# A change to a kernel

A Trainium2 kernel in Tile for eight cores. Each change is traced through the code before it is run; then its result is given, and at the end why.

## The inputs

From the reference program:

~~~python
D_MODEL = 1024
BATCH = 1
SEQ = 1024
DEPTH = 1
ATTN_HEADS = 8
ATTN_HEAD_DIM = 64
ATTN_V_DIM = 2 * ATTN_HEAD_DIM
ATTN_WIDTH = ATTN_HEADS * 2 * ATTN_HEAD_DIM
Q_BLOCK = 128
CONV_WIDTH = 512
CONV_K = 3
POOL_WINDOWS = (2, 4, 8, 16)
POOL_GROUP = 128
POOL_WIDTH = POOL_GROUP * len(POOL_WINDOWS)
N_BRANCH = 3
D_FF = -(-8 * D_MODEL // (3 * 256)) * 256
EPS = 1e-6
OFF_Q = 0
OFF_K = OFF_Q + ATTN_WIDTH
OFF_V = OFF_K + ATTN_WIDTH
OFF_CB = OFF_V + ATTN_WIDTH
OFF_CC = OFF_CB + CONV_WIDTH
OFF_CH = OFF_CC + CONV_WIDTH
OFF_POOL = OFF_CH + CONV_WIDTH
OFF_GATE = OFF_POOL + POOL_WIDTH
IN_COLS = OFF_GATE + N_BRANCH * D_MODEL
kernel_name = "hybrid_diffattn_conv_pool_gated"
_drawn_inputs = setup_float32
def setup_float32(seed: int = 0) -> dict:
    key = jax.random.key(0)
    ks = jax.random.split(key, 24)
    f32 = jnp.float32
    nrm = lambda k, shape, fan_in: jax.random.normal(k, shape, f32) * fan_in ** -0.5
    gain = lambda k, shape: 1.0 + 0.02 * jax.random.normal(k, shape, f32)
    L, D = DEPTH, D_MODEL
    return {
        "x": jax.random.normal(ks[0], (BATCH, SEQ, D), f32),
        "g_pre_mix": gain(ks[1], (L, D)),
        "w_in": nrm(ks[2], (L, D, IN_COLS), D),
        "b_gate": 0.02 * jax.random.normal(ks[3], (L, N_BRANCH * D), f32),
        "lambda_q1": 0.1 * jax.random.normal(ks[4], (L, ATTN_HEAD_DIM), f32),
        "lambda_k1": 0.1 * jax.random.normal(ks[5], (L, ATTN_HEAD_DIM), f32),
        "lambda_q2": 0.1 * jax.random.normal(ks[6], (L, ATTN_HEAD_DIM), f32),
        "lambda_k2": 0.1 * jax.random.normal(ks[7], (L, ATTN_HEAD_DIM), f32),
        "subln_g": gain(ks[8], (L, ATTN_V_DIM)),
        "w_attn_proj": nrm(ks[9], (L, ATTN_WIDTH, D), ATTN_WIDTH),
        "conv_w": nrm(ks[10], (L, CONV_K, CONV_WIDTH), CONV_K),
        "w_conv_proj": nrm(ks[11], (L, CONV_WIDTH, D), CONV_WIDTH),
        "pool_w": nrm(ks[12], (L, len(POOL_WINDOWS), POOL_GROUP, POOL_GROUP), POOL_GROUP),
        "pool_scale": 1.0 + 0.1 * jax.random.normal(ks[13], (L, POOL_WIDTH), f32),
        "w_pool_proj": nrm(ks[14], (L, POOL_WIDTH, D), POOL_WIDTH),
        "w_out": nrm(ks[15], (L, D, D), D),
        "g_post_mix": gain(ks[16], (L, D)),
        "g_pre_ffn": gain(ks[17], (L, D)),
        "w_gate_up": nrm(ks[18], (L, D, 2 * D_FF), D),
        "w_down": nrm(ks[19], (L, D_FF, D), D_FF),
        "g_post_ffn": gain(ks[20], (L, D)),
    }
def setup_float32(seed=0):
    import zlib
    import numpy as np
    out = dict(_drawn_inputs(seed))
    spreads = {}
    factors = {'b_gate': 8.0,
     'lambda_k1': 4.161,
     'lambda_q2': 4.429,
     'subln_g': 6.254,
     'g_post_mix': 3.472,
     'g_pre_ffn': 3.462,
     'g_post_ffn': 18.538,
     'pool_scale': 2.692}
    for name, (base, spread) in spreads.items():
        noise = np.random.default_rng([zlib.crc32(name.encode()), seed]).standard_normal(out[name].shape)
        drawn = base * np.exp(spread * noise) if base else spread * noise
        out[name] = __import__('jax').numpy.asarray(drawn.astype(out[name].dtype))
    for name, factor in factors.items():
        out[name] = (out[name] * factor).astype(out[name].dtype)
    return out
def setup_inputs():
    return {k: jnp.asarray(v).astype(jnp.bfloat16) for k, v in setup_float32(0).items()}
~~~

## The kernel

This version passes the check below. Parts that the changes do not touch are left out, as marked.

~~~python
import numpy as np
from concourse import mybir
import concourse.bass as bass
from concourse.libnrt import PhysicalAddress, get_dma_mask_from_physical, logical_to_physical_core_id
BF = mybir.dt.bfloat16
F32 = mybir.dt.float32
AF = mybir.ActivationFunctionType
ALU = mybir.AluOpType
AX = mybir.AxisListType
ET = mybir.EngineType
G8 = [list(range(8))]
EPS = 1e-6
NEG = -30000.0
OFF_Q, OFF_K, OFF_V = 0, 1024, 2048
OFF_CB, OFF_CC, OFF_CH, OFF_POOL, OFF_GATE = 3072, 3584, 4096, 4608, 5120
DFF = 2816
KB = 1024
PIECES = ((0, 384), (384, 256), (640, 256), (896, 128))
def input_shard_spec():
    return {}
def _bands():
    bf = mybir.dt.np(BF)
    t = np.zeros((8, 128, 8, 128), np.float64)
    a = np.arange(128)
    dist = a[None, :] - a[:, None]
    for r in range(8):
        w = 2 ** (r // 2 + 1)
# ... lines 28 to 32 left out
        t[r, :, 5] = (dist + 128 < w) / w
        first = ((dist >= 0) & (dist < w)) / np.minimum(a + 1, w)[None, :] - (dist == 0)
        t[r, :, 6] = first.astype(bf).astype(np.float64)
        t[r, :, 7] = first - t[r, :, 6]
    return t.astype(bf)
def kernel(tc, ins, outs):
    nc = tc.nc
    out = outs[0]
    sync, act, dve, pool, pe = nc.sync, nc.scalar, nc.vector, nc.gpsimd, nc.tensor
    btab = nc.inline_tensor(_bands(), name="band_table")
    w_in = ins["w_in"][0]
    x_in = ins["x"][0]
    pid = sync.partition_id()
    with (
        tc.sbuf_pool(name="big", bufs=1) as big,
        tc.sbuf_pool(name="mix", bufs=1) as mix,
        tc.sbuf_pool(name="con", bufs=1) as con,
        tc.sbuf_pool(name="tmp", bufs=2) as tmp,
        tc.psum_pool(name="ps", bufs=1) as psp,
        tc.manual_schedule(),
    ):
        def bt(shape, dt, name, off):
            return big.tile(shape, dt, name=name, offset=off)
        def mt(shape, dt, name, off, **kw):
            return mix.tile(shape, dt, name=name, offset=off, **kw)
        def ps1(shape=(128, 512), dt=F32):
            return psp.tile(list(shape), dt, name="b1", tag="b1", bufs=4)
        def pso(dt=F32):
            return ps1((128, 128), dt)[:]
        def ps2():
            return psp.tile([128, 1024], F32, name="b2", tag="b2", bufs=2)
        xsh = [bt([128, 4, 1024], BF, f"xs{h}", 8 * h * KB) for h in range(2)]
        xs = lambda i: xsh[i // 4][:, i % 4, :]
        xT = bt([128, 8, 1024], BF, "xT", 16 * KB)
        wi = bt([128, 8, 1024], BF, "wi", 32 * KB)
        wap = bt([128, 8, 1024], BF, "wap", 48 * KB)
        wcp = bt([128, 4, 1024], BF, "wcp", 64 * KB)
        wpp = bt([128, 4, 1024], BF, "wpp", 72 * KB)
        wo = bt([128, 8, 1024], BF, "wo", 80 * KB)
        guf = [bt([128, 8, 2, 512], BF, f"gu{b}", (96 + 16 * b) * KB) for b in range(3)]
        T = 144
        def ld_x(i):
            sync.dma_start(out=xs(i), in_=x_in[i * 128:(i + 1) * 128, :])
        def ld_w(dst0, n, src0, mul):
            sync.dma_start(
                out=wi[:, :, dst0:dst0 + n],
                in_=w_in[:, bass.ds(pid * mul + src0, n)].rearrange("(k p) n -> p k n", p=128),
            )
        quad = con.tile([128, 128], F32, name="quad")
        rows = con.tile([32, 128], BF, name="rows")
        R_GPRE, R_GFFN, R_PSC, R_BG, R_SUB, R_LAM = 0, 8, 16, 20, 23, 24
        zero = con.tile([128, 128], BF, name="zero")
        dve.memset(zero[:], 0.0)
        pool.memset(rows[:], 0.0)
        ident = con.tile([128, 128], BF, name="ident")
        maskn = con.tile([128, 128], BF, name="maskn")
        pool.memset(ident[:], 0.0)
        pool.affine_select(out=ident[:], in_=ident[:], compare_op=ALU.not_equal, fill=1.0,
                           base=0, pattern=[[-1, 128]], channel_multiplier=1)
        ones = con.tile([128, 128], F32, name="ones")
        pool.memset(ones[:], 1.0)
        pool.memset(maskn[:], 0.0)
        pool.affine_select(out=maskn[:], in_=maskn[:], compare_op=ALU.is_ge, fill=NEG,
                           base=0, pattern=[[-1, 128]], channel_multiplier=1)
        mhalf = con.tile([128, 1], F32, name="mhalf")
        pool.memset(mhalf[:], -0.5)
        epst = con.tile([128, 1], F32, name="epst")
        pool.memset(epst[:], EPS)
        pool.memset(quad[:], 0.0)
        for k in range(-3, 4):
            pool.affine_select(out=quad[:], in_=quad[:], compare_op=ALU.not_equal, fill=1.0,
                               base=32 * k, pattern=[[-1, 128]], channel_multiplier=1)
        identS = con.tile([128, 128], BF, name="identS")
        maskS = con.tile([128, 128], BF, name="maskS")
        pool.memset(identS[:], 0.0)
        pool.memset(maskS[:], 0.0)
        for k in (64, -64):
            pool.affine_select(out=identS[:], in_=identS[:], compare_op=ALU.not_equal, fill=1.0,
                               base=k, pattern=[[-1, 128]], channel_multiplier=1)
        for h in range(2):
            r = slice(64 * h, 64 * h + 64)
            pool.affine_select(out=maskS[r, :], in_=maskS[r, :], compare_op=ALU.is_ge, fill=NEG,
                               base=0 if h else 64, pattern=[[-1, 128]], channel_multiplier=1)
        def row(r, src, n=1, w=128):
            sync.dma_start(out=rows[r:r + n, 0:w], in_=src)
        vec = lambda nm: ins[nm][0].rearrange("(c p) -> c p", p=128)
        ld_x(0)
        row(R_GPRE, vec("g_pre_mix"), 8)
        for i in range(1, 4):
            ld_x(i)
        ld_w(0, 128, OFF_Q, 128)
        ld_w(128, 128, OFF_K, 128)
        row(R_SUB, ins["subln_g"][0:1, :])
        row(R_BG, ins["b_gate"][0].rearrange("(c p) -> c p", p=1024)[:, bass.ds(pid * 128, 128)], 3)
        ld_w(256, 128, OFF_V, 128)
        row(R_LAM, ins["lambda_q1"][0:1, :], 1, 64)
        row(R_LAM + 1, ins["lambda_k1"][0:1, :], 1, 64)
        ld_x(4)
        row(R_LAM + 2, ins["lambda_q2"][0:1, :], 1, 64)
        row(R_LAM + 3, ins["lambda_k2"][0:1, :], 1, 64)
        ld_x(5)
        row(R_PSC, vec("pool_scale"), 4)
        row(R_GFFN, vec("g_pre_ffn"), 8)
        ld_x(6)
        ld_w(384, 64, OFF_CB, 64)
        ld_w(448, 64, OFF_POOL, 64)
        ld_w(512, 64, OFF_CC, 64)
        ld_w(576, 64, OFF_CH, 64)
        ld_x(7)
        cwb = con.tile([128, 3, 64], BF, name="cwb")
        sync.dma_start(out=cwb[:], in_=ins["conv_w"][0:1, :, bass.ds(pid * 64, 64)].to_broadcast([128, 3, 64]))
        for b in (1, 2, 0):
            ld_w(640 + 128 * b, 128, OFF_GATE + 1024 * b, 128)
        bands = mt([128, 8, 128], BF, "bands", 23 * KB)
        sync.dma_start(out=bands[:], in_=btab[bass.ds(pid, 1), :, :, :].rearrange("o p a b -> (o p) a b"))
        xown = con.tile([128, 1024], BF, name="xown")
        gpm = con.tile([128, 1024], BF, name="gpm")
        gpf = con.tile([128, 256], BF, name="gpf")
        poolw = mt([128, 4, 128], BF, "poolw", 25 * KB)
        sync.dma_start(out=xown[:], in_=x_in[bass.ds(pid * 128, 128), :])
        sync.dma_start(out=poolw[:], in_=ins["pool_w"][0].rearrange("g c d -> c g d"))
        sync.dma_start(out=wcp[:], in_=ins["w_conv_proj"][0].rearrange("(k p) n -> p k n", p=128))
        sync.dma_start(out=wpp[:], in_=ins["w_pool_proj"][0].rearrange("(k p) n -> p k n", p=128))
        for nm_, t_ in (("w_attn_proj", wap), ("w_out", wo)):
            for hf_ in range(2):
                sync.dma_start(out=t_[:, hf_ * 4:(hf_ + 1) * 4, :],
                               in_=ins[nm_][0][hf_ * 512:(hf_ + 1) * 512, :].rearrange("(k p) n -> p k n", p=128))
        sync.dma_start(out=gpm[:], in_=ins["g_post_mix"][0:1, :].to_broadcast([128, 1024]))
        for q in range(4):
            sync.dma_start(out=gpf[q * 32:(q + 1) * 32, :], in_=ins["g_post_ffn"][0:1, q * 256:(q + 1) * 256].to_broadcast([32, 256]))
        wgu = ins["w_gate_up"][0]
        def ld_gu(t, b, us=(0, 1), ks=((0, 8),)):
            n = min(512, DFF - b * 512)
            for u in us:
                for k0, k1 in ks:
                    sync.dma_start(out=t[:, k0:k1, u, :n],
                                   in_=wgu[k0 * 128:k1 * 128, u * DFF + b * 512:u * DFF + b * 512 + n].rearrange("(k p) n -> p k n", p=128))
        ld_gu(guf[0], 0)
        def rstd_of(dst, ss):
            pool.tensor_scalar(out=dst, in0=ss, scalar1=EPS, scalar2=None, op0=ALU.add)
            pool.tensor_tensor(out=dst, in0=dst, in1=mhalf[:].to_broadcast(list(dst.shape)), op=ALU.pow)
        cols = con.tile([128, 32], F32, name="cols")
        gpre = cols[:, R_GPRE:R_GPRE + 8]
        gffn = cols[:, R_GFFN:R_GFFN + 8]
        psc = cols[:, R_PSC:R_PSC + 4]
        bgh = con.tile([128, 3], F32, name="bgh")
        subs = con.tile([128, 1], F32, name="subs")
        nlam = con.tile([128, 1], F32, name="nlam")
        gprec = con.tile([128, 8], F32, name="gprec")
        def warm(cnt, one=False):
            p = ps1() if one else ps2()
            for n in range(cnt):
                pe.matmul(p[:, 0:128], zero[:], zero[:], start=True, stop=True)
        def small_g():
            p = psp.tile([128, 2048], BF, name="b2", tag="b2", bufs=2)
            pe.transpose(p[:, 0:8], rows[0:8, :], ident[0:8, 0:8])
            dve.tensor_copy(out=gprec[:], in_=p[:, 0:8])
        lp = con.tile([64, 2], F32, name="lp")
        def small_rest():
            p = ps1((128, 32), BF)
            pe.transpose(p[:], rows[:], ident[0:32, 0:32])
            dve.tensor_copy(out=cols[:], in_=p[:])
            for j in range(2):
                pool.tensor_tensor(out=lp[:, j:j + 1], in0=cols[0:64, R_LAM + 2 * j:R_LAM + 2 * j + 1],
                                   in1=cols[0:64, R_LAM + 2 * j + 1:R_LAM + 2 * j + 2], op=ALU.mult)
        def small_lam():
            p = ps1((128, 2))
            pe.matmul(p[:], ones[0:64, :], lp[:], start=True, stop=True)
            lexp = con.tile([128, 2], F32, name="lexp")
            act.activation(out=lexp[:], in_=p[:], func=AF.Exp)
            dve.scalar_tensor_tensor(out=nlam[:], in0=lexp[:, 1:2], scalar=-0.2, in1=lexp[:, 0:1], op0=ALU.add, op1=ALU.subtract)
            dve.tensor_scalar(out=subs[:], in0=cols[:, R_SUB:R_SUB + 1], scalar1=0.8, scalar2=None, op0=ALU.mult)
            dve.tensor_scalar(out=bgh[:], in0=cols[:, R_BG:R_BG + 3], scalar1=0.5, scalar2=None, op0=ALU.mult)
        xss = con.tile([128, 8], F32, name="xss")
        xr = con.tile([128, 8], F32, name="xr")
        xs3b = con.tile([128, 1], F32, name="xs3b")
        Rb = bt([128, 512], F32, "Rb", 4 * KB)
        dg = bt([128, 8, 128], BF, "dg", 6 * KB)
        xhl = con.tile([128, 8], F32, name="xhl")
        xhb = con.tile([128, 4], BF, name="xhb")
        onesb = con.tile([128, 128], BF, name="onesb")
        pool.memset(onesb[:], 1.0)
        def junk_of(eng, w=1024):
            n = "ja" if eng is act else "jd"
            return tmp.tile([128, 1024], BF, name=n, tag=n, bufs=1)[:, :w]
        def sq(i, eng):
            junk = junk_of(eng)
            if eng is act:
                act.activation(out=junk, in_=xs(i), func=AF.Square, scale=1.0 / 32, accum_out=xss[:, i:i + 1])
            else:
                dve.scalar_tensor_tensor(out=junk, in0=xs(i), scalar=1.0 / 1024, in1=xs(i),
                                         op0=ALU.mult, op1=ALU.mult, accum_out=xss[:, i:i + 1])
        def rs4(h):
            s = slice(4 * h, 4 * h + 4)
            rstd_of(xr[:, s], xss[:, s])
        def xfirst():
            pts = [ps1((128, 1024), BF) for _ in range(4)]
            for i in range(4):
                for c in range(8):
                    pe.transpose(pts[c // 2][:, (c % 2) * 512 + i * 128:(c % 2) * 512 + (i + 1) * 128], xs(i)[:, c * 128:(c + 1) * 128], ident[:])
                if i < 3:
                    sq(i, dve if i % 2 else act)
            hv = slice(0, 512), slice(512, 1024)
            act.activation(out=junk_of(act, 512), in_=xs(3)[:, hv[0]], func=AF.Square, scale=1.0 / 32, accum_out=xss[:, 3:4])
            dve.scalar_tensor_tensor(out=junk_of(dve, 512), in0=xs(3)[:, hv[1]], scalar=1.0 / 1024, in1=xs(3)[:, hv[1]],
                                     op0=ALU.mult, op1=ALU.mult, accum_out=xs3b[:])
            pool.tensor_tensor(out=xss[:, 3:4], in0=xss[:, 3:4], in1=xs3b[:], op=ALU.add)
            rs4(0)
            for c in (0, 4, 1, 5, 2, 6, 3, 7):
                src = pts[c // 2][:, (c % 2) * 512:(c % 2) * 512 + 512]
                if c < 4:
                    dve.tensor_scalar(out=xT[:, c, 0:512], in0=src, scalar1=gprec[:, c:c + 1], scalar2=None, op0=ALU.mult)
                else:
                    act.activation(out=xT[:, c, 0:512], in_=src, func=AF.Copy, scale=gprec[:, c:c + 1])
        def rmm():
            dve.tensor_copy(out=xhb[:], in_=xr[:, 0:4])
            for i in range(4):
                dve.tensor_scalar(out=dg[:, i, :], in0=ident[:], scalar1=xr[:, i:i + 1], scalar2=None, op0=ALU.mult)
            dve.tensor_tensor(out=xhl[:, 0:4], in0=xr[:, 0:4], in1=xhb[:], op=ALU.subtract)
            for i in range(4):
                dve.tensor_scalar(out=dg[:, 4 + i, :], in0=ident[:], scalar1=xhl[:, i:i + 1], scalar2=None, op0=ALU.mult)
            p = ps1()
            for i in range(2):
                pe.matmul(p[:], onesb[:], dg[:, 4 * i:4 * i + 4, :].rearrange("p a b -> p (a b)"), start=(i == 0), stop=(i == 1))
            act.copy(out=Rb[:], in_=p[:])
        def xnorm1():
            rs4(1)
        def xscale1():
            act.activation(out=xs(7), in_=xs(7), func=AF.Copy, scale=xr[:, 7:8])
            for i in range(4, 7):
                dve.tensor_scalar(out=xs(i), in0=xs(i), scalar1=xr[:, i:i + 1], scalar2=None, op0=ALU.mult)
        def xtrans1(c0, c1):
            for c in range(c0, c1, 2):
                pt = ps1((128, 1024), BF) if c < 6 else psp.tile([128, 2048], BF, name="b2", tag="b2", bufs=2)
                for cc_ in range(2):
                    for j in range(4):
                        pe.transpose(pt[:, (4 * cc_ + j) * 128:(4 * cc_ + j + 1) * 128], xsh[1][:, j, (c + cc_) * 128:(c + cc_ + 1) * 128], ident[:])
                for cc_ in range(2):
                    d = xT[:, c + cc_, 512:1024]
                    sr = pt[:, cc_ * 512:(cc_ + 1) * 512]
                    if c % 4 == 0:
                        dve.tensor_scalar(out=d, in0=sr, scalar1=gprec[:, c + cc_:c + cc_ + 1], scalar2=None, op0=ALU.mult)
                    else:
                        act.activation(out=d, in_=sr, func=AF.Copy, scale=gprec[:, c + cc_:c + cc_ + 1])
        qT = bt([128, 1024], BF, "qT", (T + 0) * KB)
        kT = bt([128, 1024], BF, "kT", (T + 2) * KB)
        V = bt([128, 8, 128], BF, "V", (T + 4) * KB)
        def proj_T(col, h, two=False):
            p = ps2()[:, 0:512] if two else ps1()
            for n, k in enumerate((0, 4, 1, 5, 2, 6, 3, 7)):
                pe.matmul(p[:], wi[:, k, col:col + 128], xT[:, k, h * 512:(h + 1) * 512], start=(n == 0), stop=(n == 7))
            return p
        def qk(h, col, dst):
            p = proj_T(col, h)
            d = dst[:, h * 512:(h + 1) * 512]
            if h == 0:
                return lambda: dve.scalar_tensor_tensor(out=d, in0=p[:], scalar=1.0 if col else 0.125, in1=Rb[:], op0=ALU.mult, op1=ALU.mult)
            if col:
                dve.tensor_copy(out=d, in_=p[:])
            else:
                act.activation(out=d, in_=p[:], func=AF.Copy, scale=0.125)
        def v_(h):
            p = ps1()
            for j in range(4):
                s = 4 * h + j
                for k in range(8):
                    pe.matmul(p[:, j * 128:(j + 1) * 128], xT[:, k, s * 128:(s + 1) * 128], wi[:, k, 256:384],
                              start=(k == 0), stop=(k == 7))
            if h:
                act.copy(out=V[:, 4:8, :], in_=p[:].rearrange("p (a b) -> p a b", a=4))
                return
            def evac():
                for j in range(4):
                    act.activation(out=V[:, j, :], in_=p[:, j * 128:(j + 1) * 128], func=AF.Copy, scale=xr[:, j:j + 1])
            return evac
        GP = bt([128, 8, 128], BF, "GP", 0)
        Uc = bt([128, 8, 64], F32, "Uc", 2 * KB)
        UW = bt([128, 3, 8, 64], BF, "UW", 8 * KB)
        cps = bt([128, 8, 128], BF, "cps", 11 * KB)
        ucs = []
        def uc():
            for f in ucs:
                f()
            ucs.clear()
        def cp(h, b, two=False, late=False):
            p = ps2()[:, 0:512] if two else ps1()
            for j in range(2):
                s = 4 * h + 2 * b + j
                for k in range(8):
                    pe.matmul(p[:, j * 256:(j + 1) * 256], xT[:, k, s * 128:(s + 1) * 128], wi[:, k, 384:640],
                              start=(k == 0), stop=(k == 7))
            hc = tmp.tile([128, 2, 64], F32, name="hc")
            s0 = 4 * h + 2 * b
            pv = p[:].rearrange("p (a b) -> p a b", a=2)
            if h:
                act.copy(out=GP[:, s0:s0 + 2, :], in_=pv[:, :, 0:128])
                act.copy(out=hc[:], in_=pv[:, :, 192:256])
                dve.tensor_tensor(out=Uc[:, s0:s0 + 2, :], in0=pv[:, :, 128:192], in1=hc[:], op=ALU.mult)
            else:
                for j in range(2):
                    r = xr[:, s0 + j:s0 + j + 1]
                    act.activation(out=GP[:, s0 + j, :], in_=pv[:, j, 0:128], func=AF.Copy, scale=r)
                    act.activation(out=hc[:, j, :], in_=pv[:, j, 192:256], func=AF.Copy, scale=r)
                def umul():
                    for j in range(2):
                        r = xr[:, s0 + j:s0 + j + 1]
                        dve.scalar_tensor_tensor(out=Uc[:, s0 + j, :], in0=pv[:, j, 128:192], scalar=r, in1=hc[:, j, :],
                                                 op0=ALU.mult, op1=ALU.mult)
                ucs.append(umul)
                if not late:
                    uc()
        def taps(*js):
            for j in js:
                pool.tensor_tensor(out=UW[:, j], in0=Uc[:], in1=cwb[:, j:j + 1, :].to_broadcast([128, 8, 64]), op=ALU.mult)
        def convpool(mid):
            f = lambda t: t.rearrange("p a b -> p (a b)")
            p = ps1()
            pe.matmul(p[:, 0:64], bands[:, 6, :], GP[:, 0, 64:128], start=True, stop=False)
            pe.matmul(p[:, 0:64], bands[:, 7, :], GP[:, 0, 64:128], start=False, stop=True)
            p3 = p[:].rearrange("p (a b) -> p a b", a=8)
            pe.matmul(p3[:, 1:8, :], bands[:, 4, :], GP[:, 1:8, 64:128], start=True, stop=False)
            pe.matmul(p3[:, 1:8, :], bands[:, 5, :], GP[:, 0:7, 64:128], start=False, stop=True)
            act.copy(out=cps[:, :, 64:128], in_=p3)
            mid()
            p = ps1()
            pe.matmul(p[:], bands[:, 0, :], f(UW[:, 1]), start=True, stop=False)
            pe.matmul(p[:], bands[:, 1, :], f(UW[:, 0]), start=False, stop=False)
            pe.matmul(p[:, 64:], bands[:, 2, :], f(UW[:, 1, 0:7]), start=False, stop=False)
            pe.matmul(p[:, 64:], bands[:, 3, :], f(UW[:, 0, 0:7]), start=False, stop=False)
            pe.matmul(p[:], ident[:], f(UW[:, 2]), start=False, stop=True)
            dve.tensor_tensor(out=cps[:, :, 0:64], in0=p[:].rearrange("p (a b) -> p a b", a=8), in1=GP[:, :, 0:64], op=ALU.mult)
        ats = bt([128, 8, 128], BF, "ats", (T + 14) * KB)
        atr = mt([128, 8, 128], BF, "atr", 13 * KB)
        cpr = mt([128, 2, 512], BF, "cpr", 15 * KB)
        gts = mt([128, 3, 8, 128], BF, "gts", 0)
        gt2 = mt([128, 8, 2, 128], BF, "gt2", 17 * KB)
        gta = mt([128, 8, 128], BF, "gta", 21 * KB)
        def gate(h, g, two=False, late=False):
            p = proj_T(640 + g * 128, h, two)
            def ev():
                t = tmp.tile([128, 512], F32, name="gt", tag="f32s", bufs=2)
                if h == 0:
                    dve.tensor_tensor(out=t[:], in0=p[:], in1=Rb[:], op=ALU.mult)
                act.activation(out=t[:], in_=p[:] if h else t[:], func=AF.Tanh, scale=0.5, bias=bgh[:, g:g + 1])
                fins.append(lambda: dve.tensor_scalar(out=gts[:, g, 4 * h:4 * h + 4, :].rearrange("p a b -> p (a b)"), in0=t[:],
                                                      scalar1=0.5, scalar2=0.5, op0=ALU.mult, op1=ALU.add))
            return ev if late else ev()
        fins = []
        def fin():
            for f in fins:
                f()
            fins.clear()
        st_ = {}
        def S(i):
            W = (i + 1) * 128
            if i < 4:
                s = ps2()
                sc = [s[:, 0:W], s[:, 512:512 + W]]
            else:
                sc = [ps2()[:, 0:W] for _ in range(2)]
            for c in range(2):
                for n0 in range(0, W, 512):
                    n = min(512, W - n0)
                    pe.matmul(sc[c][:, n0:n0 + n], qT[c * 64:(c + 1) * 64, i * 128:W], kT[c * 64:(c + 1) * 64, n0:n0 + n],
                              start=True, stop=(n0 + n < W))
            for e in range(2):
                for c in range(2):
                    r = slice(c * 64, c * 64 + 64)
                    pe.matmul(sc[c][:, i * 128:W], (identS if e else ident)[r, :], (maskS if e else maskn)[r, :], start=False, stop=(e == 1))
            nm = tmp.tile([128, 2], F32, name="nm")
            ll = tmp.tile([128, 2], F32, name="ll")
            if i < 4:
                dve.tensor_reduce(out=nm[:], in_=s[:].rearrange("p (c w) -> p c w", c=2)[:, :, 0:W], axis=AX.X, op=ALU.max, negate=True)
            Ps = []
            for c in range(2):
                if i >= 4:
                    dve.tensor_reduce(out=nm[:, c:c + 1], in_=sc[c], axis=AX.X, op=ALU.max, negate=True)
                P = big.tile([128, 1024], BF, name=f"P{c}", tag=f"P{c}", offset=(T + 6 + 4 * c) * KB, bufs=2)
                act.activation(out=P[:, :W], in_=sc[c], func=AF.Exp, bias=nm[:, c:c + 1], accum_out=ll[:, c:c + 1])
                Ps.append(P)
            st_[i] = (Ps, ll)
        def DD(i):
            Ps, ll = st_[i]
            W = (i + 1) * 128
            rr = tmp.tile([128, 1], F32, name="rr")
            dve.reciprocal(out=rr[:], in_=ll[:, 1:2])
            cf = tmp.tile([128, 1], F32, name="cf")
            dve.tensor_scalar(out=cf[:], in0=ll[:, 0:1], scalar1=rr[:], scalar2=nlam[:], op0=ALU.mult, op1=ALU.mult)
            dve.scalar_tensor_tensor(out=Ps[0][:, :W], in0=Ps[1][:, :W], scalar=cf[:], in1=Ps[0][:, :W], op0=ALU.mult, op1=ALU.add)
            le = tmp.tile([128, 1], F32, name="le", tag="le", bufs=4)
            pool.tensor_scalar(out=le[:], in0=ll[:, 0:1], scalar1=ll[:, 0:1], scalar2=EPS, op0=ALU.mult, op1=ALU.mult)
            st_[i] = (Ps[0], le)
        def PT(i):
            Pd, le = st_[i]
            PTt = mix.tile([128, 8, 128], BF, name="PT", tag="PT", offset=6 * KB, bufs=2)
            st_[i] = (PTt, le)
            p = ps1((128, 1024), BF)
            for j in range(i + 1):
                pe.transpose(p[:, j * 128:(j + 1) * 128], Pd[:, j * 128:(j + 1) * 128], ident[:])
            d = PTt[:].rearrange("p a b -> p (a b)")
            W = (i + 1) * 128
            if i in (2, 5):
                act.copy(out=d[:, :W], in_=p[:, :W])
            else:
                dve.tensor_copy(out=d[:, :W], in_=p[:, :W])
        def PV(i):
            PTt, le = st_[i]
            o = pso()
            for j in range(i + 1):
                pe.matmul(o, PTt[:, j, :], V[:, j, :], start=(j == 0), stop=(j == i))
            oj = tmp.tile([128, 128], F32, name="oj")
            oc = tmp.tile([128, 128], F32, name="oc")
            dve.tensor_copy(out=oc[:], in_=o)
            os_ = tmp.tile([128, 1], F32, name="os")
            orr = tmp.tile([128, 1], F32, name="orr")
            act.activation(out=oj[:], in_=oc[:], func=AF.Square, scale=float(128 ** -0.5), accum_out=os_[:])
            pool.tensor_tensor(out=orr[:], in0=os_[:], in1=le[:], op=ALU.add)
            pool.tensor_tensor(out=orr[:], in0=orr[:], in1=mhalf[:], op=ALU.pow)
            st_[i] = (oc[:], orr)
        def yn(i):
            o, orr = st_[i]
            y = tmp.tile([128, 128], BF, name="y")
            dve.tensor_scalar(out=y[:], in0=o, scalar1=orr[:], scalar2=None, op0=ALU.mult)
            st_[i] = y
        def Y(i):
            yt = pso(BF)
            pe.transpose(yt, st_[i][:], ident[:])
            act.activation(out=ats[:, i, :], in_=yt, func=AF.Copy, scale=subs[:])
        st = con.tile([128, 16], F32, name="st")
        cc2 = mt([128, 4, 128], BF, "cc2", 10 * KB)
        pp2 = mt([128, 4, 128], BF, "pp2", 11 * KB)
        pq = mt([128, 4, 128], BF, "pq", 12 * KB)
        v3 = lambda t: t.rearrange("p (a b) -> p a b", b=128)
        m1 = mt([128, 1024], F32, "m1", 23 * KB)
        m2 = mt([128, 1024], F32, "m2", 0)
        mT = mt([128, 8, 128], BF, "mT", 4 * KB)
        def projD(wt, yt, nk, use, two=False, hs=(0, 1)):
            for h in hs:
                p = ps2()[:, 0:512] if two else ps1()
                for d in range(4):
                    for k in range(nk):
                        pe.matmul(p[:, d * 128:(d + 1) * 128], wt[:, k, (4 * h + d) * 128:(4 * h + d + 1) * 128], yt[:, k, :],
                                  start=(k == 0), stop=(k == nk - 1))
                use(h, p)
        def cptrans_a():
            for dst, lo in ((pp2, 64), (cc2, 0)):
                p = ps1((128, 512), BF)
                for j in range(4):
                    pe.transpose(p[:, j * 128:(j + 1) * 128], cpr[:, lo // 64, j * 128:(j + 1) * 128], ident[:])
                if lo:
                    act.copy(out=dst[:].rearrange("p a b -> p (a b)"), in_=p[:])
                else:
                    dve.tensor_copy(out=dst[:].rearrange("p a b -> p (a b)"), in_=p[:])
        def cptrans_b():
            p = ps1()
            for g in range(4):
                pe.matmul(p[:, g * 128:(g + 1) * 128], poolw[:, g, :], pp2[:, g, :], start=True, stop=True)
            dve.tensor_tensor(out=pq[:], in0=v3(p[:]), in1=psc.rearrange("p (a o) -> p a o", o=1).to_broadcast([128, 4, 128]), op=ALU.mult)
        def cproj(h, two=False):
            lates = []
            def use(h, p):
                late = lambda: mul(h, p)
                lates.append(late) if two else late()
            def mul(h, p):
                dve.tensor_tensor(out=v3(m1[:])[:, 4 * h:4 * h + 4], in0=v3(p[:]), in1=gt2[:, 4 * h:4 + 4 * h, 0, :], op=ALU.mult)
            projD(wcp, cc2, 4, use, two, hs=(h,))
            return lates[0] if two else None
        def pproj(h):
            def use(h, p):
                sl = slice(512 * h, 512 * h + 512)
                dve.tensor_tensor(out=v3(m2[:])[:, 4 * h:4 * h + 4], in0=v3(p[:]), in1=gt2[:, 4 * h:4 + 4 * h, 1, :], op=ALU.mult)
                pool.tensor_tensor(out=m1[:, sl], in0=m1[:, sl], in1=m2[:, sl], op=ALU.add)
            projD(wpp, pq, 4, use, hs=(h,))
        with tc.collective(replica_groups=G8, shared_outs=[cpr[:], atr[:], gt2[:], gta[:]], sems=4) as cc:
            warm(20)
            small_g()
            xfirst()
            fq = qk(0, 0, qT)
            rmm()
            sq(4, dve)
            sq(5, dve)
            fq()
            sq(6, act)
            qk(0, 128, kT)()
            small_rest()
            v_(0)()
            S(0); S(1); sq(7, dve); small_lam(); xnorm1(); DD(0); DD(1)
            cp(0, 0, late=True); xscale1(); cp(0, 1, True, late=True); PT(0); uc(); PT(1); xtrans1(0, 4); PV(0)
            xtrans1(4, 8); S(2); PV(1); yn(0); DD(2); qk(1, 0, qT); Y(0)
            act.activation(out=junk_of(act), in_=xown[:], func=AF.Square, scale=1.0 / 32, accum_out=st[:, 0:1])
            S(3); yn(1); qk(1, 128, kT); PT(2); DD(3); v_(1); Y(1); PV(2)
            S(7); yn(2); cp(1, 0); PT(3); cp(1, 1); taps(1, 0); DD(7); Y(2); PV(3); taps(2)
            S(6); g = gate(0, 1, late=True); PT(7); yn(3); g(); gate(1, 1); PV(7); DD(6); Y(3); S(5); convpool(lambda: None); fin()
            inc = cc.remote_dma_broadcast_einops(cpr[:].rearrange("p t (r c) -> p t r c", r=8), cps[:].rearrange("p s (t c) -> p s t c", t=2),
                                                 remote_sem=cc.sems[0], rearrange="R p S t c -> S p t R c")
            cc.wait_inc(cc.sems[0], inc, acquire=[cpr[:]])
            act.copy(out=guf[1][0:1, 0, 0, 0:1], in_=cps[0:1, 7, 64:65])
            ld_gu(guf[1], 1)
            ld_gu(guf[2], 2, (1,), ((0, 4),))
            yn(7); PT(6); DD(5); gate(0, 2); Y(7); PV(6)
            S(4); yn(6); fin(); gate(1, 2); PT(5); DD(4); gate(0, 0); Y(6); PV(5)
            PT(4); fin()
            inc = cc.remote_dma_broadcast_einops(gt2[:], gts[:, 1:3], remote_sem=cc.sems[3], rearrange="R p g S c -> S p R g c")
            cc.wait_inc(cc.sems[3], inc, acquire=[gt2[:]])
            act.copy(out=guf[2][0:1, 4, 1, 0:1], in_=gts[0:1, 1, 0, 0:1])
            ld_gu(guf[2], 2, (1,), ((4, 8),))
            yn(5); cptrans_a(); gate(1, 0, True); PV(4); cptrans_b(); fin(); Y(5)
            lates = [cproj(0, True), cproj(1, True)]
            yn(4); Y(4)
            gul = [bt([128, 8, 2, 512 if b < 2 else 256], BF, f"gu{3 + b}", 16 * b * KB) for b in range(3)]
            act.copy(out=guf[2][0:1, 0, 0, 0:1], in_=ats[0:1, 4, 0:1])
            ld_gu(guf[2], 2, (0,))
            act.activation(out=st[:, 8:9], in_=epst[:], func=AF.Sqrt)
            inc = cc.remote_dma_broadcast_einops(atr[:], ats[:], remote_sem=cc.sems[1], rearrange="R p S c -> S p R c")
            cc.wait_inc(cc.sems[1], inc, acquire=[atr[:]])
            inc = cc.remote_dma_broadcast_einops(gta[:], gts[:, 0], remote_sem=cc.sems[2], rearrange="R p S c -> S p R c")
            cc.wait_inc(cc.sems[2], inc, acquire=[gta[:]])
            for f in lates:
                f()
# ... lines 552 to 555 left out
        gus = guf + gul
        wd = [bt([128, 4, 1024], BF, f"wd{k}", (48 + 8 * k) * KB) for k in (2, 3, 0, 1)]
        wd.append(bt([128, 4, 1024], BF, "wd4", 80 * KB))
        wd.append(bt([128, 2, 1024], BF, "wd5", 88 * KB))
        for k in range(6):
            n = 4 if k < 5 else 2
            sync.dma_start(out=wd[k][:], in_=ins["w_down"][0][k * 512:k * 512 + n * 128, :].rearrange("(k p) n -> p k n", p=128))
        def use(h, p):
            for q in range(2):
                g = slice(4 * h + 2 * q, 4 * h + 2 * q + 2)
                dve.tensor_tensor(out=v3(m2[:])[:, g], in0=v3(p)[:, 2 * q:2 * q + 2], in1=gta[:, g, :], op=ALU.mult)
            for q in range(2):
                s = slice(512 * h + 256 * q, 512 * h + 256 * q + 256)
                g = slice(4 * h + 2 * q, 4 * h + 2 * q + 2)
                dve.tensor_tensor(out=mT[:, g, :].rearrange("p a b -> p (a b)"), in0=m1[:, s], in1=m2[:, s], op=ALU.add)
        projD(wap, atr, 8, use, True, hs=(0,))
        projD(wap, atr, 8, use, True, hs=(1,))
        mg = mt([128, 1024], BF, "mg", 10 * KB)
        hT = mt([128, 8, 128], BF, "hT", 8 * KB)
        sx = con.tile([128, 3, 5], F32, name="sx")
        pool.memset(sx[:], 0.0)
        pool.memset(sx[:, 0, 0:1], EPS)
        sm = con.tile([128, 4], F32, name="sm")
        D1 = mt([128, 128], BF, "D1", 6 * KB)
# ... lines 580 to 582 left out
        NP = len(PIECES)
        wops = [None] * NP
        two = (True, False, True, True)
        def wout(n, k0=0, k1=8):
            lo, w = PIECES[n]
            if k0 == 0:
                wops[n] = ps2()[:, 0:512] if two[n] else ps1()
            for k in range(k0, k1):
                pe.matmul(wops[n][:, :w], mT[:, k, :], wo[:, k, lo:lo + w], start=(k == 0), stop=(k == 7))
        def wsq(n):
            lo, w = PIECES[n]
            act.activation(out=junk_of(act, w), in_=wops[n][:, :w], func=AF.Square, scale=1.0 / 32, accum_out=sx[:, 0, n + 1:n + 2])
        def wmg(n):
            lo, w = PIECES[n]
            dve.tensor_tensor(out=mg[:, lo:lo + w], in0=wops[n][:, :w], in1=gpm[:, lo:lo + w], op=ALU.mult)
        def wxg(n):
            lo, w = PIECES[n]
            s = slice(lo, lo + w)
            dve.scalar_tensor_tensor(out=junk_of(dve, w), in0=mg[:, s], scalar=2.0 / 1024, in1=xown[:, s], op0=ALU.mult, op1=ALU.mult,
                                     accum_out=sx[:, 2, n + 1:n + 2])
        def wsm(n):
            lo, w = PIECES[n]
            act.activation(out=junk_of(act, w), in_=mg[:, lo:lo + w], func=AF.Square, scale=1.0 / 32, accum_out=sx[:, 1, n + 1:n + 2])
# ... lines 606 to 656 left out
        def resid(n):
            g, q = n // 4, n % 4
            gs, qs = slice(g * 32, (g + 1) * 32), slice(q * 256, (q + 1) * 256)
            dve.scalar_tensor_tensor(out=xm4[q * 32:(q + 1) * 32, g, :], in0=mg[gs, qs], scalar=r1[gs], in1=xown[gs, qs], op0=ALU.mult, op1=ALU.add)
        hf = mt([128, 22, 128], BF, "hf", 17 * KB)
        for b in range(6):
# ... lines 663 to 688 left out
            t = tmp.tile([128, 512], F32, name="ft", tag="f32s", bufs=2)
# ... lines 690 to 695 left out
            t2 = tmp.tile([128, 512], F32, name="ft2", tag="f32s", bufs=2)
# ... lines 697 to 705 left out
        ss = con.tile([128, 9], F32, name="ss")
        oall = [bt([128, 8, 256], BF, f"oall{g}", (96 + 4 * g) * KB) for g in range(4)]
        oview = out[0].rearrange("(r g s) (q c) -> g q s r c", r=8, g=4, q=4)
        def norm_a(g):
            sg = ps2()
            pe.matmul(sg[:, 0:1], quad[:], ss[:, g:g + 1], start=True, stop=True)
            act.activation(out=ss[:, 5 + g:6 + g], in_=sg[:, 0:1], func=AF.Sqrt, bias=epst[:])
            dve.reciprocal(out=ss[:, 5 + g:6 + g], in_=ss[:, 5 + g:6 + g])
            dve.scalar_tensor_tensor(out=ob[:, g, :], in0=fg[:, g, :], scalar=ss[:, 5 + g:6 + g], in1=xm4[:, g, :], op0=ALU.mult, op1=ALU.add)
        def send(cc, g):
            for arm in tc.SwitchCoreId([ET.Pool, ET.SP], n=128):
                first = arm.logical - arm.logical % 8
# ... lines 718 to 723 left out
                if rank == 0:
                    cc.wait_inc(cc.sems[g], sum(bin(m).count("1") for m in masks), acquire=[oall[g][:]])
                    for q in range(4):
                        sync.dma_start(out=oview[g, q], in_=oall[g][q * 32:(q + 1) * 32, :, :])
        with tc.collective(replica_groups=G8, shared_outs=[o[:] for o in oall], sems=4) as cc:
            def down(g, p, f0, f1):
                for f in range(f0, f1):
                    for q in range(4):
                        pe.matmul(p[q * 32:(q + 1) * 32, 0:256], hf[:, f, g * 32:(g + 1) * 32],
                                  wd[f // 4][:, f % 4, q * 256:(q + 1) * 256], start=(f == 0), stop=(f == 21))
            def close(g, p):
                act.activation(out=junk_of(act, 256), in_=p[:, 0:256], func=AF.Square, scale=1.0 / 32, accum_out=ss[:, g:g + 1])
                dve.tensor_tensor(out=fg[:, g, :], in0=p[:, 0:256], in1=gpf[:], op=ALU.mult)
# ... lines 737 to 756 left out
~~~

## The check

Each version is built for the chip and then run in the instruction-level simulator with its race detector on. The run must end, and the outputs must be finite and agree with the reference within bounds. A version can fail by a data race, a semaphore race, a deadlock, NaN or inf, wrong values, a read of memory that it has not written, or a refusal by the build. The simulator fills memory that was never written with NaN and refuses most reads of bytes that still belong to an earlier tile. Tile gives a tile its slot at its first write; tiles of one tag take their slots in the order in which the code first writes them, while other ready work may be reordered; a deadlock over slots is found when the kernel is built. The race detector takes semaphore waits and drains, with what follows from them, as order. Queue order serves between TensorE's matmuls and transposes, except in the row-tile case below; on another engine it does not order a compute instruction's write after an earlier compute instruction's read, whatever the distance. It also counts as data races, when nothing orders them, two engines on one PSUM bank and 32-partition quadrant, reads included; two matmuls from different row tiles of one tiling mode into one bank and quadrant; and two Pool instructions in which different Q7 cores both read or both write the same 16 partitions, the cores being counted from each operand's start partition. A wait on an engine's compute instruction covers its earlier compute instructions. Most reads of SBUF or PSUM bytes last written under another tensor's name are refused, padding included.

## Change 1, to the kernel above

~~~diff
--- before.py
+++ after.py
@@ -61,9 +61,14 @@
             return ps1((128, 128), dt)[:]
         def ps2():
             return psp.tile([128, 1024], F32, name="b2", tag="b2", bufs=2)
-        xsh = [bt([128, 4, 1024], BF, f"xs{h}", 8 * h * KB) for h in range(2)]
-        xs = lambda i: xsh[i // 4][:, i % 4, :]
-        xT = bt([128, 8, 1024], BF, "xT", 16 * KB)
+        x0 = bt([128, 4, 1024], BF, "xs0", 0)
+        xs = lambda i: x0[:, i, :]
+        xT = bt([128, 8, 512], BF, "xT", 16 * KB)
+        xg = bt([128, 8, 8, 64], BF, "xg", 8 * KB)
+        xo2 = bt([64, 1024], BF, "xo2", 24 * KB)
+        xm2 = bt([128, 8, 64], BF, "xm2", 26 * KB)
+        xTm = lambda k, h: xg[:, :, k, :] if h else xT[:, k, :]
+        xTl = lambda k, s: xg[:, 2 * (s - 4):2 * (s - 4) + 2, k, :] if s > 3 else xT[:, k, s * 128:(s + 1) * 128]
         wi = bt([128, 8, 1024], BF, "wi", 32 * KB)
         wap = bt([128, 8, 1024], BF, "wap", 48 * KB)
         wcp = bt([128, 4, 1024], BF, "wcp", 64 * KB)
@@ -121,24 +126,21 @@
         for i in range(1, 4):
             ld_x(i)
         ld_w(0, 128, OFF_Q, 128)
+        sync.dma_start(out=xo2[:], in_=x_in[bass.ds(pid * 64 + 512, 64), :])
         ld_w(128, 128, OFF_K, 128)
         row(R_SUB, ins["subln_g"][0:1, :])
         row(R_BG, ins["b_gate"][0].rearrange("(c p) -> c p", p=1024)[:, bass.ds(pid * 128, 128)], 3)
         ld_w(256, 128, OFF_V, 128)
         row(R_LAM, ins["lambda_q1"][0:1, :], 1, 64)
         row(R_LAM + 1, ins["lambda_k1"][0:1, :], 1, 64)
-        ld_x(4)
         row(R_LAM + 2, ins["lambda_q2"][0:1, :], 1, 64)
         row(R_LAM + 3, ins["lambda_k2"][0:1, :], 1, 64)
-        ld_x(5)
         row(R_PSC, vec("pool_scale"), 4)
         row(R_GFFN, vec("g_pre_ffn"), 8)
-        ld_x(6)
         ld_w(384, 64, OFF_CB, 64)
         ld_w(448, 64, OFF_POOL, 64)
         ld_w(512, 64, OFF_CC, 64)
         ld_w(576, 64, OFF_CH, 64)
-        ld_x(7)
         cwb = con.tile([128, 3, 64], BF, name="cwb")
         sync.dma_start(out=cwb[:], in_=ins["conv_w"][0:1, :, bass.ds(pid * 64, 64)].to_broadcast([128, 3, 64]))
         for b in (1, 2, 0):
@@ -255,32 +257,29 @@
             for i in range(2):
                 pe.matmul(p[:], onesb[:], dg[:, 4 * i:4 * i + 4, :].rearrange("p a b -> p (a b)"), start=(i == 0), stop=(i == 1))
             act.copy(out=Rb[:], in_=p[:])
-        def xnorm1():
-            rs4(1)
-        def xscale1():
-            act.activation(out=xs(7), in_=xs(7), func=AF.Copy, scale=xr[:, 7:8])
-            for i in range(4, 7):
-                dve.tensor_scalar(out=xs(i), in0=xs(i), scalar1=xr[:, i:i + 1], scalar2=None, op0=ALU.mult)
-        def xtrans1(c0, c1):
-            for c in range(c0, c1, 2):
-                pt = ps1((128, 1024), BF) if c < 6 else psp.tile([128, 2048], BF, name="b2", tag="b2", bufs=2)
-                for cc_ in range(2):
-                    for j in range(4):
-                        pe.transpose(pt[:, (4 * cc_ + j) * 128:(4 * cc_ + j + 1) * 128], xsh[1][:, j, (c + cc_) * 128:(c + cc_ + 1) * 128], ident[:])
-                for cc_ in range(2):
-                    d = xT[:, c + cc_, 512:1024]
-                    sr = pt[:, cc_ * 512:(cc_ + 1) * 512]
-                    if c % 4 == 0:
-                        dve.tensor_scalar(out=d, in0=sr, scalar1=gprec[:, c + cc_:c + cc_ + 1], scalar2=None, op0=ALU.mult)
-                    else:
-                        act.activation(out=d, in_=sr, func=AF.Copy, scale=gprec[:, c + cc_:c + cc_ + 1])
+        so = con.tile([64, 2], F32, name="so")
+        def xo_norm():
+            dve.scalar_tensor_tensor(out=junk_of(dve)[0:64, :], in0=xo2[:], scalar=1.0 / 1024, in1=xo2[:],
+                                     op0=ALU.mult, op1=ALU.mult, accum_out=so[:, 0:1])
+            pool.tensor_scalar(out=so[:, 1:2], in0=so[:, 0:1], scalar1=EPS, scalar2=None, op0=ALU.add)
+            pool.tensor_tensor(out=so[:, 1:2], in0=so[:, 1:2], in1=mhalf[0:64, :], op=ALU.pow)
+            dve.tensor_scalar(out=xo2[:], in0=xo2[:], scalar1=so[:, 1:2], scalar2=None, op0=ALU.mult)
+        def xo_send():
+            pt = psp.tile([128, 2048], BF, name="b2", tag="b2", bufs=2)
+            for c in range(8):
+                pe.transpose(pt[:, c * 64:(c + 1) * 64], xo2[:, c * 128:(c + 1) * 128], ident[0:64, 0:64])
+            dve.tensor_tensor(out=xm2[:], in0=pt[:, 0:512].rearrange("p (a b) -> p a b", a=8), op=ALU.mult,
+                              in1=gprec[:].rearrange("p (a o) -> p a o", o=1).to_broadcast([128, 8, 64]))
+            inc = cc.remote_dma_broadcast_einops(xg[:].rearrange("p r c n -> p r (c n)"), xm2[:].rearrange("p c n -> p (c n)"),
+                                                 remote_sem=cc.sems[4], repeat="R p f -> S p R f")
+            cc.wait_inc(cc.sems[4], inc, acquire=[xg[:]])
         qT = bt([128, 1024], BF, "qT", (T + 0) * KB)
         kT = bt([128, 1024], BF, "kT", (T + 2) * KB)
         V = bt([128, 8, 128], BF, "V", (T + 4) * KB)
         def proj_T(col, h, two=False):
             p = ps2()[:, 0:512] if two else ps1()
             for n, k in enumerate((0, 4, 1, 5, 2, 6, 3, 7)):
-                pe.matmul(p[:], wi[:, k, col:col + 128], xT[:, k, h * 512:(h + 1) * 512], start=(n == 0), stop=(n == 7))
+                pe.matmul(p[:].rearrange("p (r a) -> p r a", r=8) if h else p[:], wi[:, k, col:col + 128], xTm(k, h), start=(n == 0), stop=(n == 7))
             return p
         def qk(h, col, dst):
             p = proj_T(col, h)
@@ -296,7 +295,7 @@
             for j in range(4):
                 s = 4 * h + j
                 for k in range(8):
-                    pe.matmul(p[:, j * 128:(j + 1) * 128], xT[:, k, s * 128:(s + 1) * 128], wi[:, k, 256:384],
+                    pe.matmul(p[:, j * 128:(j + 1) * 128], xTl(k, s), wi[:, k, 256:384],
                               start=(k == 0), stop=(k == 7))
             if h:
                 act.copy(out=V[:, 4:8, :], in_=p[:].rearrange("p (a b) -> p a b", a=4))
@@ -319,7 +318,7 @@
             for j in range(2):
                 s = 4 * h + 2 * b + j
                 for k in range(8):
-                    pe.matmul(p[:, j * 256:(j + 1) * 256], xT[:, k, s * 128:(s + 1) * 128], wi[:, k, 384:640],
+                    pe.matmul(p[:, j * 256:(j + 1) * 256], xTl(k, s), wi[:, k, 384:640],
                               start=(k == 0), stop=(k == 7))
             hc = tmp.tile([128, 2, 64], F32, name="hc")
             s0 = 4 * h + 2 * b
@@ -503,24 +502,24 @@
                 dve.tensor_tensor(out=v3(m2[:])[:, 4 * h:4 * h + 4], in0=v3(p[:]), in1=gt2[:, 4 * h:4 + 4 * h, 1, :], op=ALU.mult)
                 pool.tensor_tensor(out=m1[:, sl], in0=m1[:, sl], in1=m2[:, sl], op=ALU.add)
             projD(wpp, pq, 4, use, hs=(h,))
-        with tc.collective(replica_groups=G8, shared_outs=[cpr[:], atr[:], gt2[:], gta[:]], sems=4) as cc:
+        with tc.collective(replica_groups=G8, shared_outs=[xg[:], cpr[:], atr[:], gt2[:], gta[:]], sems=5) as cc:
             warm(20)
             small_g()
             xfirst()
             fq = qk(0, 0, qT)
+            xo_norm()
+            fk = qk(0, 128, kT)
             rmm()
-            sq(4, dve)
-            sq(5, dve)
             fq()
-            sq(6, act)
-            qk(0, 128, kT)()
+            fk()
+            xo_send()
             small_rest()
             v_(0)()
-            S(0); S(1); sq(7, dve); small_lam(); xnorm1(); DD(0); DD(1)
-            cp(0, 0, late=True); xscale1(); cp(0, 1, True, late=True); PT(0); uc(); PT(1); xtrans1(0, 4); PV(0)
-            xtrans1(4, 8); S(2); PV(1); yn(0); DD(2); qk(1, 0, qT); Y(0)
+            S(0); S(1); small_lam(); DD(0); DD(1)
+            cp(0, 0, late=True); PT(0); S(2); cp(0, 1, True, late=True); uc(); PT(1); PV(0)
+            DD(2); S(3); PV(1); yn(0); PT(2); DD(3); qk(1, 0, qT); Y(0)
             act.activation(out=junk_of(act), in_=xown[:], func=AF.Square, scale=1.0 / 32, accum_out=st[:, 0:1])
-            S(3); yn(1); qk(1, 128, kT); PT(2); DD(3); v_(1); Y(1); PV(2)
+            yn(1); qk(1, 128, kT); v_(1); Y(1); PV(2)
             S(7); yn(2); cp(1, 0); PT(3); cp(1, 1); taps(1, 0); DD(7); Y(2); PV(3); taps(2)
             S(6); g = gate(0, 1, late=True); PT(7); yn(3); g(); gate(1, 1); PV(7); DD(6); Y(3); S(5); convpool(lambda: None); fin()
             inc = cc.remote_dma_broadcast_einops(cpr[:].rearrange("p t (r c) -> p t r c", r=8), cps[:].rearrange("p s (t c) -> p s t c", t=2),
~~~

### Trace

1. The diff, hunk by hunk.
 - Tiles: `xsh` (two 8 KiB tiles) becomes `x0` at 0. `xT` shrinks to `[128, 8, 512]`. New are `xg` at 8 KiB, `xo2` at 24 KiB and `xm2` at 26 KiB. `xTm` and `xTl` choose between `xT` and `xg`.
 - Loads: `ld_x(4..7)` go, and one 64-row load into `xo2` comes.
 - `xnorm1`, `xscale1` and `xtrans1` go. `so`, `xo_norm` and `xo_send` come, with `cc.sems[4]` and one `b2` tile.
 - `proj_T`, `v_` and `cp` read through `xTm` or `xTl`.
 - The collective gains `xg[:]` and `sems=5`. The call order changes around `S(2)`, `S(3)`, `cp` and `qk`.

2. Byte ranges per partition in `big`. `x0` is 4*1024*2 = 8192 bytes, 0 to 8 KiB. `xg` is 8*8*64*2 = 8192 bytes, 8 to 16 KiB. `xT` is 8*512*2 = 8192 bytes, 16 to 24 KiB. `xo2` is 24 to 26, `xm2` is 8*64*2 = 1024 bytes, 26 to 27, and `wi` starts at 32. The new tiles do not overlap one another. Tiles that the diff leaves alone also lie in this range: `GP` 0 to 2, `Uc` 2 to 4, `Rb` 4 to 6, `dg` 6 to 8, `UW` at `8 * KB` with 3*8*64*2 = 3072 bytes (8 to 11 KiB), and `cps` at `11 * KB` with 2048 bytes (11 to 13 KiB). So `UW` covers ranks 0 to 2 of `xg`, and `cps` covers ranks 3 and 4. Whether `xg` is dead by then is taken up in step 7.

3. New operands. `xo_norm` runs on 64 partitions; `mhalf[0:64, :]` and `so` start at partition 0, and Pool touches SBUF only. `xo2` is loaded by DMA before its first read, and `so[:, 0:1]` is written by `accum_out` before Pool reads it. The transposes take `[64, 128]` to `[128, 64]`, with `ident[0:64, 0:64]`. Eight of them fill columns 0 to 511 of a bf16 tile, which is 1 KiB in one bank. The multiply has one PSUM input, `pt`, and one SBUF input, `gprec`. The Trainium skill's PSUM page allows one tensor input from PSUM per Vector instruction, so this is legal.

4. Meaning of the indices. Rank r loads rows 512+64r to 512+64r+63. With `repeat="R p f -> S p R f"` the slot index is the sender, so `xg[:, r, c, :]` holds channel block c of those tokens. `xTl(k, 4)` takes ranks 0 and 1, tokens 512 to 639; `xTl(k, 7)` takes ranks 6 and 7, tokens 896 to 1023. `xTm(k, 1)` gives 8*64 = 512 columns in token order, and `proj_T` views its output as `[128, 8, 64]`. The rows are already scaled by rstd and `gprec`, so the h=1 branches rightly use no `xr`. Values agree if the bytes survive.

5. Removed work. `xr[:, 4:8]` is no longer written. Is it read? `rmm` uses `xr[:, 0:4]`; `v_(0)` and `cp(0, b)` use columns 0 to 3 (`s0 + j` at most 3). `sq` now runs only for i of 0 to 2 in `xfirst`, inside `x0`. No unwritten column is read.

6. Slots around the new order. `fk` holds a `b1` tile along with `fq`, and `rmm` takes a third; four exist, and the `xfirst` tiles are drained by their copies ahead of this. `S(2)` needs a `P0`/`P1` slot: `S(0)` and `S(1)` hold both, and `PT(0)` stands before `S(2)`. `PT(1)` stands before `S(3)`. That order closes the question for P.

7. The life of `xg`. After `cc.wait_inc(cc.sems[4], inc, acquire=[xg[:]])` its readers are `qk(1, 0)`, `qk(1, 128)`, `v_(1)`, `cp(1, 0)`, `cp(1, 1)` and then the three gates with h=1: `gate(1, 1)`, `gate(1, 2)` and `gate(1, 0, True)`. Each gate calls `proj_T(640 + g * 128, h, two)`, which streams `xTm(k, 1) = xg[:, :, k, :]` over all eight ranks.
 `UW` is first written at `taps(1, 0)`, on the line `S(7); yn(2); cp(1, 0); PT(3); cp(1, 1); taps(1, 0); ...`. That is ahead of all three gates. In the old code these bytes belonged to `xs1`, whose last reader was `xtrans1(4, 8)`, before `taps`; the gates read the 16 KiB `xT` at 16 to 32 KiB. The change therefore puts live data under `UW` and `cps`.

8. Does the first write of `UW` overwrite `xg`, or wait for it? A tile's slot comes free only on a release that depends on all its accessors, later ones included. The printed kernel relies on that: `wd0` at 48 KiB is filled by a `sync.dma_start` written ahead of `projD(wap, atr, 8, ...)`, which still reads `wap` at 48 to 64 KiB. That DMA has to wait for the later matmuls, and nothing those matmuls need stands behind it. So the Pool write `taps(1, 0)` must likewise wait for the last gate's read of `xg`.

9. Can the gates run without `UW`? `gate(1, 1)` is written before `convpool`, and its matmuls need only `wi`, `xg` and a `b1` tile. `gate(1, 2)` is written after `convpool(lambda: None)`. Inside `convpool` the second `p = ps1()` is first written by `pe.matmul(p[:], bands[:, 0, :], f(UW[:, 1]), ...)`, which needs `UW`.
 The cycle is: `taps` waits for the release of `xg`; the release waits for `gate(1, 2)`; `gate(1, 2)` stands behind the `convpool` matmul on TensorE; that matmul waits for `taps`.

10. Might reordering break the cycle by moving `gate(1, 2)` ahead of `convpool`? Its accumulator is `ps1()`, tag `b1`, and tiles of one tag are first written in code order. The conv accumulator is also `b1` and comes earlier. So the first matmul of `gate(1, 2)` cannot precede the one reading `UW`, and `tc.manual_schedule()` asks for the written order anyway. `gate(1, 0, True)` uses `b2`, but one reader caught in the cycle is enough. `cps` repeats the conflict: the pool half of `convpool` writes it at 11 to 13 KiB while `gate(1, 2)` still needs ranks 3 and 4.

11. Remaining places. `gul[0]` at 0 to 16 KiB comes after every gate and would only wait. `cc.sems[4]` has one increment source and one wait, and `sems=5` makes it exist. Dropping `xs1` removes no wait that another tile needed. None of these competes with steps 7 to 10.

12. Weighing. The certain fault is the overlap of `UW` and `cps` with an `xg` that is still to be read. Under release on all accessors it closes a slot cycle through Pool and TensorE on every schedule, and such a cycle is found when the kernel is built. Were the slot handed over at the first write instead, the gates would read `UW`'s bytes under the name `xg` and be refused. The `wap`/`wd0` pattern supports the waiting form, so the forecast is a deadlock.

Verdict before the run: it deadlocks (chance of passing: 4 in 100).

### Result

The version was refused by the build.

~~~text
AssertionError: matmul: the stationary operand (lhsT) lowers to [[4096, 128], [512, 2], [1, 64]], which must be a [K, M] pattern with exactly one free dimension (got 3 dims including the partition dim); slice or rearrange lhsT so its free dims merge (the compiler back end: "RHS AP can only have one free dimension")
~~~

## Trying a fix

The message rejects `xTl(k, s)` as lhsT in `v_(1)`. `xg[:, 2*(s-4):2*(s-4)+2, k, :]` spans two ranks 8*64 = 512 elements apart, hence `[512, 2], [1, 64]`: two free dims. `cp(1, b)` repeats it. The change's rank-major `xg` set it off. A repair can make one block's tokens contiguous. Storing channel block before rank does so for both callers through the broadcast's destination order, without splitting matmuls. Steps 7 to 10 name a fault this refusal hid: `taps` and `convpool` write `UW` and `cps` over `xg` before the last gates. Overlapping offset tiles wait for earlier tiles' last use, so TensorE and Pool would block each other. Their 3 and 2 KiB fit the free 27 to 32 KiB.

~~~diff
--- before.py
+++ after.py
@@ -68,6 +68,6 @@
         xo2 = bt([64, 1024], BF, "xo2", 24 * KB)
         xm2 = bt([128, 8, 64], BF, "xm2", 26 * KB)
-        xTm = lambda k, h: xg[:, :, k, :] if h else xT[:, k, :]
-        xTl = lambda k, s: xg[:, 2 * (s - 4):2 * (s - 4) + 2, k, :] if s > 3 else xT[:, k, s * 128:(s + 1) * 128]
+        xTm = lambda k, h: xg[:, k, :, :] if h else xT[:, k, :]
+        xTl = lambda k, s: xg[:, k, 2 * (s - 4):2 * (s - 4) + 2, :].rearrange("p r n -> p (r n)") if s > 3 else xT[:, k, s * 128:(s + 1) * 128]
         wi = bt([128, 8, 1024], BF, "wi", 32 * KB)
         wap = bt([128, 8, 1024], BF, "wap", 48 * KB)
@@ -271,6 +271,6 @@
             dve.tensor_tensor(out=xm2[:], in0=pt[:, 0:512].rearrange("p (a b) -> p a b", a=8), op=ALU.mult,
                               in1=gprec[:].rearrange("p (a o) -> p a o", o=1).to_broadcast([128, 8, 64]))
-            inc = cc.remote_dma_broadcast_einops(xg[:].rearrange("p r c n -> p r (c n)"), xm2[:].rearrange("p c n -> p (c n)"),
-                                                 remote_sem=cc.sems[4], repeat="R p f -> S p R f")
+            inc = cc.remote_dma_broadcast_einops(xg[:], xm2[:],
+                                                 remote_sem=cc.sems[4], repeat="R p c n -> S p c R n")
             cc.wait_inc(cc.sems[4], inc, acquire=[xg[:]])
         qT = bt([128, 1024], BF, "qT", (T + 0) * KB)
@@ -307,6 +307,6 @@
         GP = bt([128, 8, 128], BF, "GP", 0)
         Uc = bt([128, 8, 64], F32, "Uc", 2 * KB)
-        UW = bt([128, 3, 8, 64], BF, "UW", 8 * KB)
-        cps = bt([128, 8, 128], BF, "cps", 11 * KB)
+        UW = bt([128, 3, 8, 64], BF, "UW", 27 * KB)
+        cps = bt([128, 8, 128], BF, "cps", 30 * KB)
         ucs = []
         def uc():
~~~

Two ranks of one block now form 128 contiguous elements, so lhsT has one free dimension, and no later tile covers `xg` until `gul[0]`. `UW` ends at 30 KiB and `cps` at 32, where `wi` starts; `gul[1]` comes after their uses. The main risk is `repeat=` with the rank axis in the middle, although the `cpr` broadcast already has that destination shape. A slot fault in the new call order, hidden so far, is the smaller risk. Chance of passing: 80 in 100.

The patched version passed the check.

The run confirms both halves together: one free dimension for the stationary slice, and `UW` and `cps` clear of `xg`. No run tested the move of `UW` and `cps` alone, so the deadlock of steps 7 to 10 is not proven by a run. The patched version was not run on a chip. The patch cures the refused operand and keeps the whole change, at the cost of the spare 5 KiB. The first write of `gul[1]`, at 16 to 32 KiB, now waits for the last uses of `UW` and `cps`.

## Why change 1 failed

The rule comes from the message: a stationary operand is a `[K, M]` pattern whose free dimensions must merge into one. Two of them merge only where the outer step equals the inner step times the inner count; here that is 1 times 64, and the outer step is 512. Before the change `xT[:, k, s * 128:(s + 1) * 128]` kept the rule with one contiguous run of 128.

The second fault, which the build did not reach, goes by another rule: of overlapping tiles placed by offset, Tile keeps the first writes in program order, each waiting for the last use of the earlier tiles on its bytes. Before the change those bytes were `xs1`, last read by `xtrans1(4, 8)`, ahead of `taps`.

On a chip. The build refuses this version, so no program exists and nothing reaches a chip.

The trace in hindsight. The forecast was a deadlock; the result is a refusal by the build for another reason. Step 4's index arithmetic is right, but it stopped short. It worked out that `xTl(k, 4)` takes ranks 0 and 1, checked token order, and ended "Values agree if the bytes survive" without writing the access pattern. Step 3, on new operands, never visited the operands of the projection matmuls. Step 11's "None of these competes with steps 7 to 10" and the forecast in step 12 rest on that gap.

Steps 7 to 10 agree with Tile's rule for overlapping offset tiles, though no run reached the deadlock that they forecast.

Step 11 says one increment source for `cc.sems[4]`. The call is a push, to which all eight senders add, 2 each and 16 in all.

To carry over. When a matmul operand is re-laid out, write the lowered [step, count] list of the stationary operand and check that its free dims merge into one, before tracing tokens or lifetimes.
